# A change to a kernel

A Trainium2 kernel in raw Bass. Each change is traced through the code before it is run; then its result is given, and at the end why.

## The inputs

From the reference program:

~~~python
D_MODEL = 1024
BATCH = 1
SEQ = 256
DEPTH = 1
EPS = 1e-6
CONV_WIDTH = 4
N_BRANCHES = 3
GMLP_WIDTH = D_MODEL
GMLP_GROUPS = 8
GMLP_GROUP_DIM = GMLP_WIDTH // GMLP_GROUPS
GMLP_CHUNK = 128
LRU_WIDTH = D_MODEL
LRU_HEADS = 8
LRU_HEAD_DIM = LRU_WIDTH // LRU_HEADS
LRU_C = 8.0
SSD_WIDTH = D_MODEL
SSD_HEAD_DIM = 64
SSD_HEADS = SSD_WIDTH // SSD_HEAD_DIM
SSD_GROUPS = 4
SSD_HEADS_PER_GROUP = SSD_HEADS // SSD_GROUPS
SSD_STATE = 128
SSD_CHUNK = 128
SSD_CONV_DIM = SSD_WIDTH + 2 * SSD_GROUPS * SSD_STATE
MLP_HIDDEN = 4 * D_MODEL
GMLP_IN = 2 * GMLP_WIDTH
LRU_IN = 2 * LRU_WIDTH
SSD_IN = SSD_WIDTH + SSD_CONV_DIM + SSD_HEADS
GATE_IN = N_BRANCHES * D_MODEL
D_IN = GMLP_IN + LRU_IN + SSD_IN + GATE_IN
SPLIT_POINTS = (GMLP_IN,
                GMLP_IN + LRU_IN,
                GMLP_IN + LRU_IN + SSD_WIDTH,
                GMLP_IN + LRU_IN + SSD_WIDTH + SSD_CONV_DIM,
                GMLP_IN + LRU_IN + SSD_IN)
HEAD_DIM = 64
ATT_HEADS = 8
D_FF = 2816
def setup_inputs(seed=0):
    out = dict(first_inputs(seed))
    for name, value in second_inputs(seed + 1).items():
        if name != "x":
            out[name + "_2"] = value
    return out
def setup_inputs(seed=0):
    import zlib
    import numpy as np
    out = dict(_drawn_inputs(seed))
    spreads = {}
    factors = {'lru_b_r': 8.0,
     'lru_b_i': 6.653,
     'rwkv_w2_2': 2.798,
     'rwkv_k_k_2': 2.768,
     'rwkv_lnx_w_2': 3.679,
     'rwkv_lnx_b_2': 22.2,
     'ffn2_post_g_2': 3.543,
     'attn_out_g_2': 2.824,
     'rwkv_r_k_2': 2.892}
    for name, (base, spread) in spreads.items():
        noise = np.random.default_rng([zlib.crc32(name.encode()), seed]).standard_normal(out[name].shape)
        drawn = base * np.exp(spread * noise) if base else spread * noise
        out[name] = __import__('jax').numpy.asarray(drawn.astype(out[name].dtype))
    for name, factor in factors.items():
        out[name] = (out[name] * factor).astype(out[name].dtype)
    return out
~~~

## The kernel

This version passes the check below. Parts that the changes do not touch are left out, as marked.

~~~python
from contextlib import ExitStack
import numpy as np
import concourse.bass as bass
from concourse import mybir
F32 = mybir.dt.float32
F32R = mybir.dt.float32r
ALU = mybir.AluOpType
ACT = mybir.ActivationFunctionType
AX_X = mybir.AxisListType.X
P = 128
T = 256
D = 1024
# ... lines 13 to 15 left out
RING = 4
# ... lines 17 to 23 left out
HD = 64
AB = 4
RC = 64
NRC = T // RC
# ... lines 28 to 45 left out
        self.name, self.dram, self.first, self.n = name, dram, first, n
# ... lines 47 to 55 left out
    def seg(name, dram, first, n, operand, kt=KB):
# ... lines 57 to 100 left out
def tiles(eng, n, peel=False):
    first = 1 if peel else 0
    for i in range(first * RING):
        yield i, i % RING, i // RING
    groups = n // RING - first
    if groups > 1:
        with eng.Fori(first, first + groups) as q:
            for j in range(RING):
                yield q * RING + j, j, q
        done = n // RING * RING
    else:
        done = first * RING
    for i in range(done, n):
        yield i, i % RING, i // RING
# ... lines 115 to 119 left out
    def do(self, ins):
        ins.then_inc(self.sem, 1)
        self.n += 1
    def settle(self, back=0):
        self.eng.wait_ge(self.sem, self.n - back)
SMALL_EVENTS = (
    "x_in consts_in lru_w_in step_v step_a sq rms_mm rms_sqrt hi_ready lo_ready tiles_used evacuated "
    "act_out op_ready zeroed ssd_silu conv_done rs_col_mm dt_mm rs_ready sp_z sp_exp sp_ln sp_u adt acs_mm acs "
    "ds_exp xs_tr xs_ev b_tr b_ev cb_mm cbm xdec st_mm st_ev rb_mm e_min e_exp ex_exp mt ce y_mm y_ev "
    "yz gn_sq gn_mm gn_sqrt gn_done "
    "v_sum_mm v_cent v_sq v_var_mm v_sqrt v_scaled v_norm v_tr v_ev gws mix_mm mix_ev "
    "merged lru_conv ri_mm ri_sig lru_at lru_q lru_sqrt lru_done ssd_done "
    "hid_t hid_w "
    "x_final "
# ... lines 134 to 140 stand in the diff
    k = Kit()
    k.nc = nc
    def sb(name, shape, dtype=F32):
        return ctx.enter_context(nc.sbuf_tensor(name, shape, dtype))
    k.raw = sb("raw_ring", [P, RING, TILE])
    k.whi = sb("weight_hi", [P, RING, TILE], F32R)
    k.wlo = sb("weight_lo", [P, RING, TILE], F32R)
# ... lines 148 to 150 left out
    k.ident = sb("ident", [P, P])
    k.tri = sb("tri", [P, P])
    k.blk = sb("block_ones", [P, P])
# ... lines 154 to 164 left out
    k.arena = sb("arena", [P, arena_floats + 6 * KB * T])
# ... lines 166 to 171 left out
    k.slots = [ctx.enter_context(nc.psum_tensor(f"product{i}", [P, 512], F32)) for i in range(RING)]
    k.bank = [ctx.enter_context(nc.psum_tensor(f"bank{i}", [P, 512], F32)) for i in range(4)]
    k.half_bank = [k.bank, k.slots]
    k.landed = [ctx.enter_context(nc.semaphore(f"landed{i}")) for i in range(RING)]
    k.s = {name: ctx.enter_context(nc.semaphore(name)) for name in SMALL_EVENTS}
    k.segs = {g.name: g for g in plan()}
    k.total = sum(g.n for g in k.segs.values())
# ... lines 179 to 183 left out
    for name, _, buf in OPERANDS:
# ... lines 185 to 190 left out
    def region(start, blocks, width=T):
        return k.arena[:, start:start + blocks * width].rearrange("p (b t) -> p b t", b=blocks)
# ... lines 193 to 231 left out
    k.stack = sb("stacked_identity", [P, RC])
    k.us = region(0, 15)
# ... lines 234 to 237 left out
    k.kk = region(6144, 4)
    k.reset = k.arena[:, 20000:21024]
    k.bv = region(1024, 4)
    k.y_att = region(10784, 4)
    k.ia = region(11808, 8)
    k.lc = region(13856, 8)
    k.lx = region(15904, 8)
    k.en = region(17952, 8)
    k.kd = region(20000, 8)
    tail = arena_floats
    k.cbaq = k.arena[:, tail + 4096:tail + 12288].rearrange("p (w d b t) -> p w d b t", w=4, d=2, b=AB)
    k.att_v = region(tail, NCH, 512)
    k.att_s = region(tail + 1024, 2, 512)
# ... lines 251 to 266 stand in the diff
def col(k, name, b=0):
    c = COLS[name] + b
    return k.cols[:, c:c + 1]
class Small:
    def __init__(self, k):
# ... lines 272 to 292 left out
def sync_program(k, sp, a, out):
    for seg in k.segs.values():
        w = seg.kt * P
        for i, j, _ in tiles(sp, seg.n, peel=seg.start == 0):
            slot = (seg.start + j) % RING
            if seg.start or not isinstance(i, int) or i >= RING:
                sp.wait_ge(k.s["lo_ready"], i + (seg.start - RING + 1))
            src = a[seg.dram][at(sp, i + seg.first), :, :].rearrange("o p n -> p (o n)")
            sp.dma_start(k.raw[:, slot, 0:w], src).then_inc(k.landed[slot], 16)
    sp.wait_ge(k.s["out_done"], 1)
# ... lines 303 to 312 stand in the diff
    mm = k.nc.tensor.matmul
    for i, j, _ in tiles(pe, seg.n, peel=seg.start == 0):
        slot = (seg.start + j) % RING
        pe.wait_ge(k.s["lo_ready"], i + (seg.start + 1))
        if seg.start or not isinstance(i, int) or i >= RING:
            pe.wait_ge(k.s["evacuated"], i + (seg.start - RING + 1))
        w_hi, w_lo, ps = k.whi[:, slot, :], k.wlo[:, slot, :], k.slots[slot][:, 0:T]
# ... lines 320 to 327 left out
def column_sums(k, src, blocks, bank, weights=None):
    for b in range(blocks):
        last = k.nc.tensor.matmul(bank, (weights or k.ones)[:], src[:, b, :], start=b == 0, stop=b == blocks - 1)
    return last
def tensor_program(k, pe):
    s, mm, c = k.s, k.nc.tensor.matmul, Small(k)
    pe.wait_ge(s["consts_in"], 16 * CONST_DMAS)
    norms = [0]
    def rms_sums(src):
        norms[0] += 1
        pe.wait_ge(s["sq"], 2 * norms[0])
        column_sums(k, src, KB, k.bank[0][:, 0:T]).then_inc(s["rms_mm"], 1)
# ... lines 340 to 343 left out
        last = mm(k.bank[1][:, ch:ch + 1], k.rs[:, ch * P:(ch + 1) * P], k.ident[:, 0:1], start=True, stop=True)
    last.then_inc(s["rs_col_mm"], 1)
    op = k.made["hn"]
    for ch in range(NCH):
        tok = slice(ch * P, (ch + 1) * P)
# ... lines 349 to 358 left out
    mm(k.bank[1][:, 32:64], k.ones[:], c.adt, start=True, stop=True).then_inc(s["acs_mm"], 1)
# ... lines 360 to 370 left out
        last = k.nc.tensor.transpose(k.bank[2][:, g * P:(g + 1) * P], k.xc[:, 8 + g, 0:P], k.ident[:])
    last.then_inc(s["b_tr"], 1)
    for ch in range(NCH):
# ... lines 374 to 377 left out
        for g in range(GROUPS):
            tok = slice(ch * P, (ch + 1) * P)
# ... lines 380 to 449 left out
    for b in range(KB):
# ... lines 451 to 453 left out
        mm(k.bank[2 + b % 2][:, T:512], k.wi[:, b, :], k.xb[:, b, :], start=True, stop=True).then_inc(s["ri_mm"], 1)
# ... lines 455 to 460 left out
    for c1 in range(UP_CHUNKS):
# ... lines 462 to 468 left out
        for c1 in range(len(FF2_CHUNKS)):
# ... lines 470 to 477 left out
    def lora(which, src, banks, half=None):
        rows = slice(0, P) if half is None else slice(64 * half, 64 * half + 64)
# ... lines 480 to 486 left out
    lora(0, k.us[:, 12, :], k.bank[2:4], 1).then_inc(s["w_mm"], 1)
# ... lines 488 to 490 left out
    lora(1, k.us[:, 13, :], k.bank[2:4], 1).then_inc(s["a_mm"], 1)
    pe.wait_ge(s["rope_in"], 48)
    pe.wait_ge(s["evacuated"], k.segs["qkv"].start + 12)
    for b in range(8):
        last = mm(k.slots[b // 2][:, (b % 2) * T:(b % 2 + 1) * T], k.pre[:, 2, 0:P], k.qkv[:, b, :],
                  start=True, stop=True)
# ... lines 497 to 500 left out
    lora(2, k.us[:, 14, :], k.bank[0:2]).then_inc(s["g_mm"], 1)
    s4 = k.slots
    def by_head(out, lhs, rhs, start=True, stop=True):
        for rows in (slice(0, HD), slice(HD, P)):
            last = mm(out[rows], lhs[rows], rhs[rows], start=start, stop=stop)
        return last
# ... lines 507 to 523 left out
    for h in range(ATT_HEADS):
# ... lines 525 to 540 left out
        if h == 1:
            pe.wait_ge(s["kk_sq"], 1)
            for b in range(AB):
                last = mm(k.slots[b // 2][:, (b % 2) * T:(b % 2 + 1) * T], k.blk[:], k.en[:, b, :],
                          start=True, stop=True)
            last.then_inc(s["kk_mm"], 1)
        if h == 4:
            pe.wait_ge(s["kk_sqrt"], 1)
            pe.wait_ge(s["lw_scan"], 1)
            for c in range(NRC):
                for b in range(AB):
# ... lines 552 to 558 stand in the diff
            last = k.nc.tensor.transpose(k.slots[b // 2][:, (b % 2) * T + ch * P:(b % 2) * T + (ch + 1) * P],
                                         k.att_o[:, ch, b * P:(b + 1) * P], k.ident[:])
# ... lines 561 to 656 stand in the diff
        pe.wait_ge(s["y_norm"], n + 1)
        for b in range(AB):
            for c in chunks:
                last = by_head(s4[b // 2][:, (b % 2) * T + c * RC:(b % 2) * T + (c + 1) * RC], k.ytok[:, c, b, :],
                               k.stack[:])
    last.then_inc(s["y_fm"], 1)
    dense(k, pe, "out_2")
    rms_sums(k.sq)
    ffn("ffn2")
def vector_evacuate(k, v, name, write, first=0, last=None):
    seg = k.segs[name]
    last = seg.n if last is None else last
    for i, j, q in tiles(v, last - first):
        slot = (seg.start + first + j) % RING
        v.wait_ge(k.s["tiles_used"], i + (seg.start + first + 1))
        write(i + first, i + (seg.start + first), j, q, k.slots[slot][:, 0:T])
def vector_to_scalar(k, v, name, first=0, last=None):
    base = k.act_before[name]
    def write(i, t, j, q, product):
        if base or not isinstance(i, int) or i >= RING:
            v.wait_ge(k.s["act_out"], i + (base - RING + 1))
# ... lines 678 to 680 left out
def make_operand(k, v, steps, name, first, src, scalar=None):
    op = k.made[name]
    if op.free:
        v.wait_ge(k.s["tiles_used"], op.free)
    n = len(src)
    for b in range(n + 1):
        if b < n:
            hi = op.hi[:, first + b, :]
            if scalar is None:
                steps.do(k.nc.vector.tensor_copy(hi, src[b]))
            else:
                steps.do(k.nc.vector.tensor_scalar(hi, src[b], scalar(b), None, ALU.mult))
        if b > 0:
            steps.settle(1 if b < n else 0)
            hi, lo = op.hi[:, first + b - 1, :].bitcast(F32), op.lo[:, first + b - 1, :]
            if scalar is None:
                ins = k.nc.vector.tensor_tensor(lo, src[b - 1], hi, ALU.subtract)
            else:
                ins = k.nc.vector.scalar_tensor_tensor(lo, src[b - 1], scalar(b - 1), hi, ALU.mult, ALU.subtract)
            ins.then_inc(k.s["op_ready"], 1)
def vector_rms(k, v, steps, sem, value, dst=None):
# ... lines 702 to 704 left out
def conv(k, v, steps, src, dst, blocks, w, bias, n_blocks):
    for tap in range(4):
        for b in blocks:
            x, wt = src[:, b, tap:tap + T], col(k, w, tap * n_blocks + b)
# ... lines 709 to 713 left out
def gated_sum(k, v, gate, first=False):
    def write(i, t, j, q, product):
# ... lines 716 to 719 left out
        if not first:
            v.wait_ge(k.s["evacuated"], t + 1)
            k.nc.vector.tensor_tensor(m, m, g, ALU.add).then_inc(k.s["merged"], 1)
    return write
def vector_program(k, v):
    s, c, nv = k.s, Small(k), k.nc.vector
    st = Steps(v, s["step_v"])
# ... lines 727 to 815 left out
    nv.tensor_tensor(k.xdec.rearrange("p (h q) -> p h q", h=16), k.xdt[:, 0, :].rearrange("p (h q) -> p h q", h=16),
                     c.ds.unsqueeze(2).to_broadcast([P, 16, 64]), ALU.mult).then_inc(s["xdec"], 1)
    for ch in range(NCH):
        v.wait_ge(s["cb_mm"], ch + 1)
        nv.tensor_tensor(k.cbm[:, ch * 4:ch * 4 + 4, :], k.bank[3 - ch][:].rearrange("p (g t) -> p g t", g=4),
                         k.tri[:].unsqueeze(1).to_broadcast([P, 4, P]), ALU.mult).then_inc(s["cbm"], 1)
# ... lines 822 to 831 left out
    def y_out(b):
        v.wait_ge(s["y_mm"], 2 * b + 2)
        nv.scalar_tensor_tensor(k.xc[:, b, :], k.xc[:, b, :], col(k, "ssd_d", b), k.bank[2 + b % 2][:, 0:T],
                                ALU.mult, ALU.add).then_inc(s["y_ev"], 1)
# ... lines 836 to 870 left out
    for half in range(2):
        h4 = slice(4 * half, 4 * half + 4)
# ... lines 873 to 884 left out
    for n in range(4):
        v.wait_ge(s["mix_mm"], n + 1)
        two = slice(2 * n, 2 * n + 2)
        nv.tensor_tensor(k.gmix[:].rearrange("p (g c t) -> p g c t", g=2, c=NCH),
                         k.bank[n % 2][:].rearrange("p (g c t) -> p g c t", g=2, c=NCH),
                         k.bs[:, two, :].unsqueeze(2).to_broadcast([P, 2, NCH, P]), ALU.add).then_inc(s["mix_ev"], 1)
# ... lines 891 to 900 left out
    def lru(half):
        h4 = slice(4 * half, 4 * half + 4)
# ... lines 903 to 926 left out
    def add_to(dst, first=False):
# ... lines 928 to 935 left out
    def accumulate(name, dst, first=False):
        if not first:
            v.wait_ge(s["evacuated"], k.segs[name].start)
        vector_evacuate(k, v, name, add_to(dst, first))
        v.wait_ge(s["evacuated"], k.segs[name].start + 8)
# ... lines 941 to 948 left out
    def split_hidden(op, block, base, e):
# ... lines 950 to 954 left out
        nv.tensor_tensor(lo, hid, hi.bitcast(F32), ALU.subtract).then_inc(s["op_ready"], 1)
# ... lines 956 to 973 left out
    def scaled(dst, src, name, factor=None):
# ... lines 975 to 1016 left out
    sm = k.small
# ... lines 1018 to 1026 left out
    def plain(dst, offset=0):
# ... lines 1028 to 1032 left out
    v.wait_ge(s["evacuated"], k.segs["rwkv_in"].start + 15)
# ... lines 1034 to 1052 left out
    def kk_squares():
# ... lines 1054 to 1056 left out
        nv.tensor_tensor(k.en[:, 0:4, :], k.kk[:], k.kk[:], ALU.mult).then_inc(s["kk_sq"], 1)
# ... lines 1058 to 1065 left out
    def decay_before():
        st.settle()
        nv.tensor_tensor(wide(k.lx), wide(k.lc), wide(k.lw), ALU.subtract).then_inc(s["lw_scan"], 1)
# ... lines 1069 to 1076 left out
    def kk_norm(half):
        v.wait_ge(s["kk_sqrt"], 1)
        root = wide(k.en[:, 4 + 2 * half:6 + 2 * half, :])
        st.do(nv.tensor_scalar(root, root, 1e-12, None, ALU.max))
        st.settle()
        st.do(nv.reciprocal(wide(k.en[:, 2 * half:2 * half + 2, :]), root))
    def kk_and_a():
        st.settle()
        st.do(nv.tensor_tensor(k.kk[:], k.kk[:], k.en[:, 0:4, :], ALU.mult))
        st.settle()
        v.sem_inc(s["l_ex"], 1)
# ... lines 1088 to 1093 stand in the diff
        elif h == 1:
            decay_scans()
        elif h == 2:
            decay_before()
# ... lines 1098 to 1107 stand in the diff
    for n in range(4):
        two = k.qkv[:, 2 * n:2 * n + 2, :]
        st.do(nv.tensor_tensor(two, two, bc(k.pre[:, 0, :], 2), ALU.mult))
        o = k.att_s[:, n % 2, :].rearrange("p (b t) -> p b t", b=2)
        st.do(nv.tensor_tensor(o, k.slots[n][:].rearrange("p (b t) -> p b t", b=2), bc(k.pre[:, 1, :], 2), ALU.mult))
        st.settle()
        nv.tensor_tensor(two, two, o, ALU.add).then_inc(s["rope_ev"], 1)
    v.wait_ge(s["att_in"], 16)
    def attention_probabilities(h):
# ... lines 1117 to 1120 left out
        nv.scalar_tensor_tensor(sc, k.slots[2 + h % 2][:], HD ** -0.5, wide(k.att_mask), ALU.mult,
                                ALU.add).then_inc(s["s_ev"], 1)
# ... lines 1123 to 1141 left out
    den = sm[:, 112:128].rearrange("p (h i) -> p i h", i=2)
    for it in range(NCH):
        o = k.att_o[:, it, :].rearrange("p (h q) -> p h q", h=8)
        st.do(nv.tensor_tensor(o, k.bank[it][:].rearrange("p (h q) -> p h q", h=8),
                               den[:, it, :].unsqueeze(2).to_broadcast([P, 8, 64]), ALU.mult))
    st.settle()
    sq = k.att_p.rearrange("p a b -> p (a b)")
    st.do(nv.tensor_tensor(sq, k.att_o.rearrange("p a b -> p (a b)"), k.att_o.rearrange("p a b -> p (a b)"), ALU.mult))
# ... lines 1150 to 1155 stand in the diff
    v.wait_ge(s["o_sqrt"], 1)
    st.do(nv.reciprocal(sm[:, 160:176], sm[:, 144:160]))
    st.settle()
    o = k.att_o.rearrange("p a (h q) -> p (a h) q", h=8)
    nv.tensor_tensor(o, o, sm[:, 160:176].unsqueeze(2).to_broadcast([P, 16, 64]), ALU.mult).then_inc(s["o_fin"], 1)
    v.wait_ge(s["ex_exp2"], 1)
    v.wait_ge(s["p_exp"], 1)
    v.wait_ge(s["g_mm"], 1)
    for d in range(2):
# ... lines 1165 to 1180 stand in the diff
    over4 = lambda x: x.unsqueeze(1).to_broadcast([P, 4, RC])
    stack4 = over4(k.stack[:])
    BEFORE, BEFORE_OR_SAME = 6, 7
# ... lines 1184 to 1214 stand in the diff
                                for c1 in range(256 + 32 * n, 288 + 32 * n, 8))
        wide4 = lambda x: x.unsqueeze(3).to_broadcast([P, 2, AB, RC])
        st.do(nv.tensor_reduce(mean, y, AX_X, ALU.add))
        st.settle()
        st.do(nv.tensor_scalar(mean, mean, 1.0 / HD, None, ALU.mult))
        st.settle()
        st.do(nv.tensor_tensor(y, y, wide4(mean), ALU.subtract))
        st.settle()
        st.do(nv.tensor_tensor(k.ysq, y, y, ALU.mult))
        st.settle()
        nv.tensor_reduce(var, k.ysq, AX_X, ALU.add).then_inc(s["y_sq"], 1)
        v.wait_ge(s["y_sqrt"], n + 1)
# ... lines 1227 to 1251 stand in the diff
                    v.wait_ge(s["t_ev"], 10 * j + 2 * level + h - 1)
                    nv.tensor_tensor(k.tc[:, h4(h), :], bank64(h, 1), k.tc[:, h4(h), :],
# ... lines 1254 to 1269 stand in the diff
            v.wait_ge(s["sa_mm"], 2 * j + h + 1)
            nv.tensor_copy(k.sa[:, h4(h), :], bank64(h, 0)).then_inc(s["sa_ev"], 1)
        if j + 1 < NRC:
            begin_inverse(j + 1)
            for h in range(2):
                v.wait_ge(s["ss_mm"], 2 * j + h + 1)
                w = wt[:, h4(h), chunk_of(h, j)].unsqueeze(2).to_broadcast([P, 4, RC])
# ... lines 1277 to 1284 left out
        for h in range(2):
# ... lines 1286 to 1289 left out
            ins.then_inc(s["y_taken"], 1)
    v.wait_ge(s["y_taken"], 2 * NRC)
# ... lines 1292 to 1309 left out
def scalar_segment(k, act, name, work=None, first=0, last=None, every=1):
    seg = k.segs[name]
    last = seg.n if last is None else last
# ... lines 1313 to 1318 left out
    for i, j, q in counted:
        t0 = seg.start + first + ahead
        if not isinstance(i, int) or t0 + i < k.total:
            slot = (t0 + j) % RING
            act.wait_ge(k.landed[slot], q * 16 + 16 * ((t0 + j) // RING + 1))
            if seg.start + first or not isinstance(i, int) or i >= 1:
                act.wait_ge(k.s["tiles_used"], i + (t0 - RING + 1))
            k.nc.scalar.activation(k.whi[:, slot, :], k.raw[:, slot, :], ACT.Copy).then_inc(k.s["hi_ready"], 1)
# ... lines 1327 to 1329 left out
def scalar_function(k, act, name, func, dst, bias=None, first=0):
    base = k.act_before[name]
    def work(i, j, q):
        o = dst[:, at(act, i), :].rearrange("p o t -> p (o t)")
        src = k.pre[:, (base + first + j) % RING, :]
# ... lines 1335 to 1341 left out
def scalar_program(k, act, a):
    s, c, na = k.s, Small(k), k.nc.scalar
    st = Steps(act, s["step_a"])
    f = na.activation
    act.dma_start(k.x[:], a["x"]).then_inc(s["x_in"], 16)
    for dst, name in ((k.cols[:], "cols"), (k.ones[:], "ones"), (k.ident[:], "ident"), (k.tri[:], "tri"),
                      (k.wdt[:], "w_dt"), (Small(k).dtb_alog, "dt_rows"), (k.gws, "gmlp_w"), (k.bs, "gmlp_b"),
                      (k.blk[:], "blk"), (k.stack[:], "stack")):
        act.dma_start(dst, a[name]).then_inc(s["consts_in"], 16)
    for t in range(RING - 1):
        act.wait_ge(k.landed[t], 16)
        f(k.whi[:, t, :], k.raw[:, t, :], ACT.Copy).then_inc(s["hi_ready"], 1)
    act.wait_ge(s["x_in"], 16)
    norms = [0]
    def root_mean_square(src, sq):
        for half in range(2):
            h4 = slice(4 * half, 4 * half + 4)
            f(sq[:, h4, :], src[:, h4, :], ACT.Square).then_inc(s["sq"], 1)
# ... lines 1360 to 1367 left out
    def silu(n):
        act.wait_ge(s["conv_done"], n + 1)
        h4 = slice(4 * n, 4 * n + 4)
        f(k.xc[:, h4, :], k.xc[:, h4, :], ACT.Silu).then_inc(s["ssd_silu"], 1)
# ... lines 1372 to 1388 left out
    f(k.bt, k.bank[2][:], ACT.Copy).then_inc(s["b_ev"], 1)
    for half in range(2):
        act.wait_ge(s["st_mm"], half + 1)
        f(k.state[:, half * 512:half * 512 + 512], k.bank[(1, 2)[half]][:], ACT.Copy).then_inc(s["st_ev"], 1)
# ... lines 1393 to 1405 left out
    for half in range(2):
        h4 = slice(4 * half, 4 * half + 4)
        act.wait_ge(s["v_cent"], half + 1)
        f(k.gm_sq[:, h4, :], k.v[:, h4, :], ACT.Square).then_inc(s["v_sq"], 1)
# ... lines 1410 to 1412 left out
    for b in range(KB):
        act.wait_ge(s["v_scaled"], b + 1)
        f(k.v[:, b, :], k.v[:, b, :], ACT.Identity, bias=col(k, "gmlp_ln_b", b)).then_inc(s["v_norm"], 1)
    scalar_segment(k, act, "gate_c", scalar_function(k, act, "gate_c", ACT.Sigmoid, k.g, ("b_gate", 16)))
    for n in range(4):
        act.wait_ge(s["v_tr"], n + 1)
        ch, half = n // 2, n % 2
        f(k.vt[:, ch, half * 512:half * 512 + 512], k.bank[n % 2][:], ACT.Copy).then_inc(s["v_ev"], 1)
# ... lines 1421 to 1425 left out
    for b in range(KB):
        act.wait_ge(s["ri_mm"], b + 1)
        f(k.r[:, b, :], k.bank[2 + b % 2][:, 0:T], ACT.Sigmoid, bias=col(k, "lru_b_r", b)).then_inc(s["ri_sig"], 1)
        f(k.i[:, b, :], k.bank[2 + b % 2][:, T:512], ACT.Sigmoid, bias=col(k, "lru_b_i", b)).then_inc(s["ri_sig"], 1)
# ... lines 1430 to 1437 left out
    def root(half):
        h4 = slice(4 * half, 4 * half + 4)
        act.wait_ge(s["lru_q"], half + 1)
        f(k.t[:, h4, :], k.t[:, h4, :], ACT.Sqrt).then_inc(s["lru_sqrt"], 1)
# ... lines 1442 to 1470 left out
    act.wait_ge(s["tiles_used"], k.segs["ffn1_down2"].start + 8)
# ... lines 1472 to 1480 left out
    f(k.us[:, 12, :], k.us[:, 12, :], ACT.Tanh).then_inc(s["lora_in"], 1)
    f(k.us[:, 14, :], k.us[:, 14, :], ACT.Sigmoid).then_inc(s["lora_in"], 1)
    def sigmoids(dst, mm_event, bias, event):
        act.wait_ge(s[mm_event], 1)
        for n in range(8):
            f(dst[:, n, :], k.bank[n // 2][:, (n % 2) * T:(n % 2 + 1) * T], ACT.Sigmoid,
              bias=col(k, bias, n)).then_inc(s[event], 1)
# ... lines 1488 to 1493 left out
        last = f(k.gout[:, 2 * n:2 * n + 2, :], k.bank[n][:].rearrange("p (b t) -> p b t", b=2), ACT.Copy)
    last.then_inc(s["g_ev"], 1)
    for ch in range(NCH):
        act.wait_ge(s["vt_tr"], ch + 1)
        f(k.att_v[:, ch, :], k.slots[ch][:], ACT.Copy).then_inc(s["vt_ev"], 1)
    sm = k.small
    for h in range(ATT_HEADS):
# ... lines 1501 to 1514 left out
        if h == 5:
            act.wait_ge(s["v_tok_mm"], 1)
            for n in range(2):
                f(k.vtok[:, 2 * n:2 * n + 2].rearrange("p c b v -> p (c b v)"), k.slots[n][:],
                  ACT.Copy).then_inc(s["v_tok_ev"], 1)
    act.wait_ge(s["l_ex"], 1)
    f(k.en, k.lc, ACT.Exp, scale=-1.0).then_inc(s["n_exp"], 1)
    f(k.lx, k.lx, ACT.Exp).then_inc(s["ex_exp2"], 1)
    act.wait_ge(s["n_exp"], 1)
    f(k.lc, k.lc, ACT.Exp).then_inc(s["p_exp"], 1)
    act.wait_ge(s["o_sq"], 1)
    f(sm[:, 144:160], sm[:, 128:144], ACT.Sqrt, bias=k.eps[:, 0:1], scale=1.0 / HD).then_inc(s["o_sqrt"], 1)
    bank64 = lambda h, n: k.half_bank[h][n][:, 0:4 * RC].rearrange("p (u t) -> p u t", u=4)
    def y_root(n):
        c0 = 256 + 32 * n
# ... lines 1530 to 1545 stand in the diff
                    f(k.xs[:, 4 * h:4 * h + 4, :], bank64(h, 3), ACT.Copy).then_inc(s["x_ev"], 1)
            if j == NRC - 1 and level == 2:
                y_root(0)
    y_root(1)
    scalar_segment(k, act, "out_2")
    next_norm(k.f)
    ffn("ffn2")
def second_constants():
# ... lines 1554 to 1565 left out
    for d in range(2):
        before = (s < r) if d == 0 else (s > r)
        levels = [before & (s // (2 << n) == r // (2 << n)) & (s >> n != r >> n) for n in range(6)]
        by_direction += levels + [before, before | (s == r)]
    masks = np.concatenate([np.tile(np.asarray(m, np.float32), (2, 1)) for m in by_direction], axis=1)
    return {
# ... lines 1572 to 1575 left out
        "stack": np.tile(np.eye(RC, dtype=np.float32), (2, 1)),
    }
def build_program(nc, a, out):
    with ExitStack() as ctx:
# ... lines 1580 to 1582 left out
        def _(sp):
            sync_program(k, sp, a, out)
        @block.gpsimd
        def _(pool):
            gpsimd_program(k, pool)
        @block.scalar
        def _(act):
            scalar_program(k, act, a)
        @block.vector
        def _(v):
            vector_program(k, v)
        @block.tensor
        def _(pe):
            tensor_program(k, pe)
def weight_tiles(w):
    rows, cols = w.shape
# ... lines 1599 to 1658 left out
~~~

## The check

Each version is built for the chip and then run in the instruction-level simulator with its race detector on. The run must end, and the outputs must be finite and agree with the reference within bounds. A version can fail by a data race, a semaphore race, a deadlock, NaN or inf, wrong values, a read of memory that it has not written, or a refusal by the build. The simulator fills memory that was never written with NaN and refuses most reads of bytes that still belong to an earlier tile.

## Change 1, to the kernel above

~~~diff
--- before.py
+++ after.py
@@ -134,7 +134,7 @@
     "rope_in att_in rwkv_in masks_in shifted lora_in w_mm w_sig a_mm a_sig g_mm g_ev kk_sq kk_mm kk_sqrt "
     "lw_scan l_ex ex_exp2 n_exp p_exp bonus_in bonus_mm rope_mm rope_ev "
     "vt_tr vt_ev s_mm s_ev s_red s_exp p_tr p_ev o_mm o_sq o_sqrt o_fin o_tr "
-    "v_tok_mm v_tok_ev cbaq_made gb_mm gc_mm gb_ev gc_ev y_taken tok_tr tok_ev zn u_mm uc_ev t_mm t_ev tt_mm tt_ev bonus_ev "
+    "v_tok_mm v_tok_ev cbaq_made z_made za_made zq_made z_cleared gb_mm gc_mm gb_ev gc_ev y_taken tok_tr tok_ev zn u_mm uc_ev zu_ev ztt t_mm t_ev tt_mm tt_ev bonus_ev "
     "x_mm x_ev sa_mm sa_ev yy_mm yy_ev ss_mm ss_ev y_sq y_sqrt y_norm y_fm out_done"
 ).split()
 def allocate(nc, ctx):
@@ -251,16 +251,19 @@
     k.att_p = region(tail + 2048, 2, 512)
     k.att_o = region(tail + 3072, NCH, 512)
     k.att_mask = region(22048, 2)
-    unit = lambda n: region(11808 + 512 * n, 8, RC)
+    units = lambda start, width: region(start, 8, width)
     k.vtok = k.arena[:, 4096:5120].rearrange("p (c b v) -> p c b v", b=AB, c=NRC)
     k.masks = k.arena[:, 5120:6144]
     k.levels = k.masks.rearrange("p (d m t) -> p d m t", d=2, m=8)
+    k.zc, k.zb, k.za, k.zq = units(6144, P), units(0, P), units(2048, P), units(7712, P)
+    k.ysq = k.arena[:, 7168:7680].rearrange("p (c b v) -> p c b v", b=AB, c=2)
     k.ytok = k.arena[:, 8736:9760].rearrange("p (c b v) -> p c b v", b=AB, c=NRC)
-    k.ysq = k.arena[:, 9760:10272].rearrange("p (c b v) -> p c b v", b=AB, c=2)
-    k.nt, k.tc, k.ttc, k.uc, k.xs, k.sa, k.st, k.aac, k.aqc, k.aqb = (unit(n) for n in range(10))
-    k.zn = [unit(10), unit(11)]
-    k.tok = k.arena[:, 17952:18976].rearrange("p (n u f) -> p n u f", n=2, u=8)
-    k.bonus = k.kk
+    k.xs, k.sa = units(9760, RC), units(10272, RC)
+    k.st, k.nt, k.tc, k.ttc = (units(11808 + 512 * n, RC) for n in range(4))
+    k.ztt, k.uc, k.zu, k.zn = units(13856, P), units(14880, RC), units(15392, P), units(16416, P)
+    k.zaac, k.zaqc, k.zaqb = (units(17440 + 1024 * n, P) for n in range(3))
+    k.ctok, k.btok = units(20512, P), units(21536, P)
+    k.bonus = region(tail + 4096, 4)
     k.yf = region(7712, 4)
     k.lora = k.arena[:, tail + 10240:tail + 11776].rearrange("p (w n) -> p w n", w=3)
     return k
@@ -303,10 +306,18 @@
     sp.dma_start(out, k.x[:]).then_inc(k.s["x_in"], 16)
     sp.wait_ge(k.s["x_in"], 32)
 def gpsimd_program(k, pool):
-    for t, slot, _ in tiles(pool, k.total):
-        pool.wait_ge(k.s["hi_ready"], t + 1)
-        k.nc.gpsimd.tensor_tensor(k.wlo[:, slot, :], k.raw[:, slot, :], k.whi[:, slot, :].bitcast(F32),
-                                  ALU.subtract).then_inc(k.s["lo_ready"], 1)
+    def low_parts(first, last):
+        for i, j, _ in tiles(pool, last - first):
+            slot = (first + j) % RING
+            pool.wait_ge(k.s["hi_ready"], i + (first + 1))
+            k.nc.gpsimd.tensor_tensor(k.wlo[:, slot, :], k.raw[:, slot, :], k.whi[:, slot, :].bitcast(F32),
+                                      ALU.subtract).then_inc(k.s["lo_ready"], 1)
+    before_rwkv = k.segs["out_2"].start + RING - 1
+    low_parts(0, before_rwkv)
+    pool.wait_ge(k.s["cbaq_made"], 1)
+    for z in (k.zn, k.zaac, k.zaqc, k.zaqb, k.zu):
+        k.nc.gpsimd.memset(z, 0.0).then_inc(k.s["z_cleared"], 1)
+    low_parts(before_rwkv, k.total)
 def dense(k, pe, name):
     seg = k.segs[name]
     op = k.made[seg.operand]
@@ -552,7 +563,14 @@
                     last = by_head(s4[c // 2][:, (c % 2) * T + b * RC:(c % 2) * T + (b + 1) * RC],
                                    k.us[:, 8 + b, c * RC:(c + 1) * RC], k.stack[:])
             last.then_inc(s["v_tok_mm"], 1)
-    pe.wait_ge(s["v_tok_ev"], 2)
+        if h == 5:
+            pe.wait_ge(s["v_tok_ev"], 2)
+            pe.wait_ge(s["bonus_in"], 1)
+            for b in range(AB):
+                last = mm(s4[b // 2][:, (b % 2) * T:(b % 2 + 1) * T], k.blk[:], k.bonus[:, b, :],
+                          start=True, stop=True)
+            last.then_inc(s["bonus_mm"], 1)
+    pe.wait_ge(s["bonus_ev"], 2)
     pe.wait_ge(s["o_fin"], 1)
     for b in range(AB):
         for ch in range(NCH):
@@ -561,96 +579,93 @@
     last.then_inc(s["o_tr"], 1)
     def block_chunk(u, j):
         return u % 4, (j if u < 4 else NRC - 1 - j)
-    def products(name, n, bank, j):
+    def products(name, z, bank, j):
         for h in range(2):
             for u in range(4 * h, 4 * h + 4):
                 b, c = block_chunk(u, j)
-                tok = slice(c * RC, (c + 1) * RC)
-                last = by_head(k.half_bank[h][bank][:, (u % 4) * P:(u % 4 + 1) * P].rearrange("p (w t) -> p w t", w=2),
-                               k.cbaq[:, n, h, b, tok], k.cbaq[:, 2:4, h, b, tok])
+                last = mm(k.half_bank[h][bank][:, (u % 4) * P:(u % 4 + 1) * P].rearrange("p (w t) -> p w t", w=2),
+                          z[:, u, :], k.cbaq[:, 2:4, h, b, c * RC:(c + 1) * RC], start=True, stop=True)
             last.then_inc(s[name], 1)
     def per_unit(h, bank, lhs, rhs):
         for u in range(4 * h, 4 * h + 4):
-            last = by_head(k.half_bank[h][bank][:, (u % 4) * RC:(u % 4 + 1) * RC], lhs[:, u, :], rhs(u))
+            last = mm(k.half_bank[h][bank][:, (u % 4) * RC:(u % 4 + 1) * RC], lhs[:, u, :], rhs(u),
+                      start=True, stop=True)
         return last
-    pe.wait_ge(s["cbaq_made"], 1)
-    products("gb_mm", 1, 3, 0)
+    pe.wait_ge(s["z_made"], 2)
+    products("gb_mm", k.zb, 3, 0)
     for j in range(NRC):
         for h in range(2):
             if j:
                 pe.wait_ge(s["sa_ev"], 2 * j)
             pe.wait_ge(s["zn"], 12 * j + h + 1)
-            per_unit(h, 0, k.zn[0], lambda u: k.stack[:]).then_inc(s["u_mm"], 1)
+            per_unit(h, 0, k.zn, lambda u: k.stack[:]).then_inc(s["u_mm"], 1)
         if j:
             pe.wait_ge(s["ss_ev"], 2 * j)
-        products("gc_mm", 0, 1, j)
+        products("gc_mm", k.zc, 1, j)
         if j:
             pe.wait_ge(s["y_taken"], 2 * j)
-        for h in range(2):
-            for n in range(2):
+        for n, z in enumerate((k.zc, k.zb)):
+            for h in range(2):
+                if n == 1:
+                    pe.wait_ge(s["tok_ev"], 4 * j + h + 1)
                 for u in range(4 * h, 4 * h + 4):
-                    b, c = block_chunk(u, j)
-                    last = by_head(k.half_bank[h][2][:, n * T + (u % 4) * RC:n * T + (u % 4 + 1) * RC],
-                                   k.cbaq[:, n, h, b, c * RC:(c + 1) * RC], k.stack[:])
-            last.then_inc(s["tok_tr"], 1)
+                    last = k.nc.tensor.transpose(k.half_bank[h][2][:, (u % 4) * P:(u % 4 + 1) * P], z[:, u, :],
+                                                 k.ident[:])
+                last.then_inc(s["tok_tr"], 1)
         for level in range(1, 6):
             for h in range(2):
                 pe.wait_ge(s["zn"], 12 * j + 2 * level + h + 1)
                 pe.wait_ge(s["t_ev"], 10 * j + 2 * level + h - 1)
-                per_unit(h, 0, k.zn[level % 2], lambda u: k.tc[:, u, :]).then_inc(s["u_mm"], 1)
+                per_unit(h, 0, k.zn, lambda u: k.tc[:, u, :]).then_inc(s["u_mm"], 1)
             if level == 5:
                 if j:
+                    pe.wait_ge(s["za_made"], j)
                     pe.wait_ge(s["ss_ev"], 2 * j)
                 for h in range(2):
                     pe.wait_ge(s["gb_ev"], 2 * j + h + 1)
-                    if j == 0:
-                        pe.wait_ge(s["bonus_ev"], h + 1)
                     for u in range(4 * h, 4 * h + 4):
                         b, c = block_chunk(u, j)
                         o = k.half_bank[h][3][:, (u % 4) * RC:(u % 4 + 1) * RC]
                         if j:
-                            by_head(o, k.cbaq[:, 2, h, b, c * RC:(c + 1) * RC], k.st[:, u, :], True, False)
-                        last = by_head(o, k.aac[:, u, :], k.vtok[:, c, b, :], j == 0, True)
+                            mm(o, k.za[:, u, :], k.st[:, u, :], start=True, stop=False)
+                        last = mm(o, k.zaac[:, u, :], k.vtok[:, c, b, :], start=j == 0, stop=True)
                     last.then_inc(s["x_mm"], 1)
             for h in range(2):
-                pe.wait_ge(s["tt_ev"], 12 * j + 2 * level + h - 1)
+                pe.wait_ge(s["ztt"], 12 * j + 2 * level + h - 1)
                 if level == 1:
                     pe.wait_ge(s["gc_ev"], 2 * j + h + 1)
-                    pe.wait_ge(s["tok_ev"], 2 * j + h + 1)
-                pe.wait_ge(s["uc_ev"], 10 * j + 2 * level + h - 1)
+                    pe.wait_ge(s["tok_ev"], 4 * j + h + 3)
                 if level < 5:
-                    per_unit(h, 1, k.ttc, lambda u: k.uc[:, u, :]).then_inc(s["t_mm"], 1)
-                per_unit(h, 2, k.uc, lambda u: k.ttc[:, u, :]).then_inc(s["tt_mm"], 1)
-            if j == 0 and level == 2:
-                pe.wait_ge(s["bonus_in"], 1)
-                pe.wait_ge(s["gb_ev"], 2)
-                for h in range(2):
-                    for b in (2 * h, 2 * h + 1):
-                        last = mm(k.half_bank[h][3][:, (b % 2) * T:(b % 2 + 1) * T], k.blk[:], k.bonus[:, b, :],
-                                  start=True, stop=True)
-                    last.then_inc(s["bonus_mm"], 1)
+                    pe.wait_ge(s["uc_ev"], 8 * j + 2 * level + h - 1)
+                    per_unit(h, 1, k.ztt, lambda u: k.uc[:, u, :]).then_inc(s["t_mm"], 1)
+                pe.wait_ge(s["zu_ev"], 10 * j + 2 * level + h - 1)
+                pe.wait_ge(s["tt_ev"], 12 * j + 2 * level + h - 1)
+                per_unit(h, 2, k.zu, lambda u: k.ttc[:, u, :]).then_inc(s["tt_mm"], 1)
         for h in range(2):
-            pe.wait_ge(s["tt_ev"], 12 * j + h + 11)
+            pe.wait_ge(s["ztt"], 12 * j + h + 11)
             pe.wait_ge(s["x_ev"], 2 * j + h + 1)
-            per_unit(h, 0, k.ttc, lambda u: k.xs[:, u, :]).then_inc(s["sa_mm"], 1)
+            per_unit(h, 0, k.ztt, lambda u: k.xs[:, u, :]).then_inc(s["sa_mm"], 1)
         if j + 1 < NRC:
-            products("gb_mm", 1, 3, j + 1)
+            pe.wait_ge(s["z_made"], 2 * j + 4)
+            products("gb_mm", k.zb, 3, j + 1)
         for h in range(2):
             pe.wait_ge(s["sa_ev"], 2 * j + h + 1)
             for u in range(4 * h, 4 * h + 4):
                 b, c = block_chunk(u, j)
                 o = k.half_bank[h][1][:, (u % 4) * RC:(u % 4 + 1) * RC]
-                by_head(o, k.tok[:, 0, u, :], k.vtok[:, c, b, :], True, False)
-                last = by_head(o, k.tok[:, 1, u, :], k.sa[:, u, :], False, True)
+                mm(o, k.ctok[:, u, :], k.vtok[:, c, b, :], start=True, stop=False)
+                last = mm(o, k.btok[:, u, :], k.sa[:, u, :], start=False, stop=True)
             last.then_inc(s["ss_mm"], 1)
+        if j:
+            pe.wait_ge(s["zq_made"], j)
         for h in range(2):
             for u in range(4 * h, 4 * h + 4):
                 b, c = block_chunk(u, j)
                 o = k.half_bank[h][2][:, (u % 4) * RC:(u % 4 + 1) * RC]
-                by_head(o, k.aqc[:, u, :], k.vtok[:, c, b, :], True, False)
+                mm(o, k.zaqc[:, u, :], k.vtok[:, c, b, :], start=True, stop=False)
                 if j:
-                    by_head(o, k.cbaq[:, 3, h, b, c * RC:(c + 1) * RC], k.st[:, u, :], False, False)
-                last = by_head(o, k.aqb[:, u, :], k.sa[:, u, :], False, True)
+                    mm(o, k.zq[:, u, :], k.st[:, u, :], start=False, stop=False)
+                last = mm(o, k.zaqb[:, u, :], k.sa[:, u, :], start=False, stop=True)
             last.then_inc(s["yy_mm"], 1)
     pe.wait_ge(s["y_taken"], 2 * NRC)
     for n, chunks in enumerate(((1, 2), (0, 3))):
@@ -1088,6 +1103,20 @@
         for d in range(2):
             st.do(nv.scalar_tensor_tensor(k.ia[:, 4 * d:4 * d + 4, :], k.ia[:, 4 * d:4 * d + 4, :], -1.0, k.kk[:],
                                           ALU.mult, ALU.mult))
+    def bonus():
+        st.settle()
+        st.do(nv.tensor_tensor(k.bonus[:], k.kd[:, 0:4, :], k.kd[:, 4:8, :], ALU.add))
+        st.settle()
+        for b in range(AB):
+            st.do(nv.tensor_scalar(k.bonus[:, b, :], k.bonus[:, b, :], col(k, "rwkv_r_k_2", b), 0.5,
+                                   ALU.mult, ALU.mult))
+        st.settle()
+        nv.tensor_tensor(k.bonus[:], k.bonus[:], k.us[:, 0:4, :], ALU.mult).then_inc(s["bonus_in"], 1)
+    def bonus_values():
+        v.wait_ge(s["bonus_mm"], 1)
+        for n in range(2):
+            nv.tensor_tensor(k.bv[:, 2 * n:2 * n + 2, :], k.slots[n][:].rearrange("p (b t) -> p b t", b=2),
+                             k.us[:, 8 + 2 * n:10 + 2 * n, :], ALU.mult).then_inc(s["bonus_ev"], 1)
     def rwkv_inputs(h):
         if h == 0:
             kk_squares()
@@ -1098,10 +1127,15 @@
         elif h == 3:
             directed_keys(0)
             directed_keys(1)
-        elif h < 6:
-            kk_norm(h - 4)
+        elif h == 4:
+            kk_norm(0)
+            bonus()
+        elif h == 5:
+            kk_norm(1)
         elif h == 6:
             kk_and_a()
+        elif h == 8:
+            bonus_values()
     v.wait_ge(s["rope_in"], 48)
     bc = lambda x, n: x.unsqueeze(1).to_broadcast([P, n, x.shape[-1]])
     v.wait_ge(s["rope_mm"], 4)
@@ -1150,6 +1184,7 @@
     st.settle()
     nv.tensor_reduce(sm[:, 128:144], sq.rearrange("p (g q) -> p g q", q=64), AX_X, ALU.add).then_inc(s["o_sq"], 1)
     v.wait_ge(s["n_exp"], 1)
+    v.wait_ge(s["bonus_mm"], 1)
     c_, b_, a_, q_ = (k.cbaq[:, n].rearrange("p d b t -> p (d b) t") for n in range(4))
     st.do(nv.tensor_tensor(c_, k.kd[:], k.en[:], ALU.mult))
     st.do(nv.tensor_tensor(b_, k.ia[:], k.en[:], ALU.mult))
@@ -1165,16 +1200,16 @@
         d4 = slice(4 * d, 4 * d + 4)
         st.do(nv.tensor_tensor(a_[:, d4, :], k.kk[:], k.lx[:, d4, :], ALU.mult))
         st.do(nv.tensor_tensor(q_[:, d4, :], k.us[:, 0:4, :], k.lc[:, d4, :], ALU.mult))
+    wt = sm[:, 176:208].rearrange("p (u c) -> p u c", u=8)
+    for d, at_end in ((0, RC - 1), (1, 0)):
+        st.do(nv.tensor_copy(wt[:, 4 * d:4 * d + 4, :],
+                             k.lc[:, 4 * d:4 * d + 4, :].rearrange("p b (c t) -> p b c t", c=NRC)[:, :, :, at_end]))
     st.settle()
     v.sem_inc(s["cbaq_made"], 1)
     v.wait_ge(s["o_tr"], 1)
     for b in range(AB):
         st.do(nv.tensor_scalar(k.y_att[:, b, :], k.slots[b // 2][:, (b % 2) * T:(b % 2 + 1) * T],
                                col(k, "attn_out_g_2", b), None, ALU.mult))
-    wt = sm[:, 176:208].rearrange("p (u c) -> p u c", u=8)
-    for d, at_end in ((0, RC - 1), (1, 0)):
-        st.do(nv.tensor_copy(wt[:, 4 * d:4 * d + 4, :],
-                             k.lc[:, 4 * d:4 * d + 4, :].rearrange("p b (c t) -> p b c t", c=NRC)[:, :, :, at_end]))
     v.wait_ge(s["masks_in"], 32)
     st.settle()
     h4 = lambda h: slice(4 * h, 4 * h + 4)
@@ -1184,31 +1219,45 @@
     bank64 = lambda h, n: k.half_bank[h][n][:, 0:4 * RC].rearrange("p (u t) -> p u t", u=4)
     bank128 = lambda h, n: k.half_bank[h][n][:].rearrange("p (u w t) -> p u w t", u=4, w=2)
     chunk_of = lambda h, j: j if h == 0 else NRC - 1 - j
+    blk2 = k.blk[:].rearrange("p (h t) -> p h t", h=2)
+    def spread_inputs(z, n, j):
+        for h in range(2):
+            c1 = chunk_of(h, j)
+            dst, src = z[:, h4(h), :], k.cbaq[:, n, h, :, c1 * RC:(c1 + 1) * RC]
+            last = nv.tensor_tensor(dst.rearrange("p n (h t) -> p n h t", h=2),
+                                    src.unsqueeze(2).to_broadcast([P, 4, 2, RC]),
+                                    blk2.unsqueeze(1).to_broadcast([P, 4, 2, RC]), ALU.mult)
+            if h == 0:
+                st.do(last)
+        return last
+    def on_diagonal(dst, h, src, other, op):
+        for g in range(2):
+            rows = slice(HD * g, HD * g + HD)
+            last = nv.tensor_tensor(dst[rows, h4(h), HD * g:HD * g + HD], src[rows], other[rows], op)
+            if g == 0:
+                st.do(last)
+        return last
     def masked(dst, src, h, mask):
-        return nv.tensor_tensor(dst[:, h4(h), :], src, over4(k.levels[:, h, mask]), ALU.mult)
+        return on_diagonal(dst, h, src, over4(k.levels[:, h, mask]), ALU.mult)
     def level_part(j, level, h):
-        masked(k.zn[level % 2], k.nt[:, h4(h), :], h, level).then_inc(s["zn"], 1)
+        masked(k.zn, k.nt[:, h4(h), :], h, level).then_inc(s["zn"], 1)
     def begin_inverse(j):
         for h in range(2):
             v.wait_ge(s["gb_mm"], 2 * j + h + 1)
-            st.do(masked(k.nt, bank128(h, 3)[:, :, 0, :], h, BEFORE))
+            st.do(nv.tensor_tensor(k.nt[:, h4(h), :], bank128(h, 3)[:, :, 0, :], over4(k.levels[:, h, BEFORE]),
+                                   ALU.mult))
         for h in range(2):
-            st.settle(1 - h)
+            st.settle()
             level_part(j, 0, h)
         for h in range(2):
+            st.do(nv.tensor_tensor(k.ttc[:, h4(h), :], k.nt[:, h4(h), :], over4(k.levels[:, h, 0]), ALU.mult))
+        ident4 = k.ident[:].unsqueeze(1).to_broadcast([P, 4, P])
+        for h in range(2):
             v.wait_ge(s["zn"], 12 * j + h + 1)
-            nv.tensor_tensor(k.ttc[:, h4(h), :], k.zn[0][:, h4(h), :], stack4, ALU.add).then_inc(s["tt_ev"], 1)
-    def bonus():
-        st.do(nv.tensor_tensor(k.kd[:, 0:4, :], k.kd[:, 0:4, :], k.kd[:, 4:8, :], ALU.add))
-        st.settle()
-        for b in range(AB):
-            st.do(nv.tensor_scalar(k.kd[:, b, :], k.kd[:, b, :], col(k, "rwkv_r_k_2", b), 0.5, ALU.mult, ALU.mult))
-        st.settle()
-        nv.tensor_tensor(k.bonus[:], k.kd[:, 0:4, :], k.us[:, 0:4, :], ALU.mult).then_inc(s["bonus_in"], 1)
-    def bonus_values(h):
-        v.wait_ge(s["bonus_mm"], h + 1)
-        nv.tensor_tensor(k.bv[:, 2 * h:2 * h + 2, :], k.half_bank[h][3][:].rearrange("p (b t) -> p b t", b=2),
-                         k.us[:, 8 + 2 * h:10 + 2 * h, :], ALU.mult).then_inc(s["bonus_ev"], 1)
+            nv.tensor_tensor(k.ztt[:, h4(h), :], k.zn[:, h4(h), :], ident4, ALU.add).then_inc(s["ztt"], 1)
+        st.settle()
+        for h in range(2):
+            nv.tensor_tensor(k.ttc[:, h4(h), :], k.ttc[:, h4(h), :], stack4, ALU.add).then_inc(s["tt_ev"], 1)
     def y_norm(n):
         y = (k.ytok[:, 1:3], k.ytok[:, 0:4:3])[n]
         mean, var, root, inv = (sm[:, c1:c1 + 8].rearrange("p (c b) -> p c b", c=2)
@@ -1227,25 +1276,37 @@
         st.do(nv.reciprocal(inv, root))
         st.settle()
         nv.tensor_tensor(y, y, wide4(inv), ALU.mult).then_inc(s["y_norm"], 1)
+    spread_inputs(k.zc, 0, 0).then_inc(s["z_made"], 1)
+    spread_inputs(k.zb, 1, 0).then_inc(s["z_made"], 1)
+    v.wait_ge(s["z_cleared"], 5)
     begin_inverse(0)
     for j in range(NRC):
         for h in range(2):
             v.wait_ge(s["u_mm"], 12 * j + h + 1)
             nv.tensor_tensor(k.tc[:, h4(h), :], bank64(h, 0), stack4, ALU.add).then_inc(s["t_ev"], 1)
         for h in range(2):
+            v.wait_ge(s["ztt"], 12 * j + h + 1)
             level_part(j, 1, h)
         for h in range(2):
             v.wait_ge(s["gc_mm"], 2 * j + h + 1)
-            st.do(masked(k.aac, bank128(h, 1)[:, :, 0, :], h, BEFORE))
-            masked(k.aqc, bank128(h, 1)[:, :, 1, :], h, BEFORE_OR_SAME).then_inc(s["gc_ev"], 1)
-        for h in range(2):
-            masked(k.aqb, bank128(h, 3)[:, :, 1, :], h, BEFORE_OR_SAME).then_inc(s["gb_ev"], 1)
+            st.do(masked(k.zaac, bank128(h, 1)[:, :, 0, :], h, BEFORE))
+            masked(k.zaqc, bank128(h, 1)[:, :, 1, :], h, BEFORE_OR_SAME).then_inc(s["gc_ev"], 1)
         for level in range(1, 6):
             if level < 5:
                 for h in range(2):
-                    v.wait_ge(s["u_mm"], 12 * j + 2 * level + h - 1)
-                    v.wait_ge(s["tt_ev"], 12 * j + h + 1)
+                    v.wait_ge(s["u_mm"], 12 * j + 2 * level + h + 1)
                     level_part(j, level + 1, h)
+            if level == 1:
+                for h in range(2):
+                    masked(k.zaqb, bank128(h, 3)[:, :, 1, :], h, BEFORE_OR_SAME).then_inc(s["gb_ev"], 1)
+            elif level == 2 and j:
+                spread_inputs(k.za, 2, j).then_inc(s["za_made"], 1)
+            elif level in (3, 4) and j + 1 < NRC:
+                v.wait_ge(s["tok_tr"], 4 * j + 4)
+                n = level - 3
+                spread_inputs((k.zc, k.zb)[n], n, j + 1).then_inc(s["z_made"], 1)
+            elif level == 5 and j:
+                spread_inputs(k.zq, 3, j).then_inc(s["zq_made"], 1)
             for h in range(2):
                 if level < 5:
                     v.wait_ge(s["t_mm"], 8 * j + 2 * level + h - 1)
@@ -1254,16 +1315,12 @@
                                      ALU.add).then_inc(s["t_ev"], 1)
                 v.wait_ge(s["tt_mm"], 10 * j + 2 * level + h - 1)
                 v.wait_ge(s["tt_ev"], 12 * j + 2 * level + h - 1)
+                on_diagonal(k.ztt, h, bank64(h, 2), k.ttc[:, h4(h), :], ALU.add).then_inc(s["ztt"], 1)
+                v.wait_ge(s["ztt"], 12 * j + 2 * level + h + 1)
                 nv.tensor_tensor(k.ttc[:, h4(h), :], bank64(h, 2), k.ttc[:, h4(h), :],
                                  ALU.add).then_inc(s["tt_ev"], 1)
-            if j == 0:
-                if level == 1:
-                    bonus()
-                elif level == 2:
-                    make_operand(k, v, st, "y_mix", 0, [k.y_att[:, b, :] for b in range(AB)])
-                elif level == 3:
-                    bonus_values(0)
-                    bonus_values(1)
+            if j == 0 and level == 2:
+                make_operand(k, v, st, "y_mix", 0, [k.y_att[:, b, :] for b in range(AB)])
             if j == NRC - 1 and level == 2:
                 y_norm(0)
         for h in range(2):
@@ -1530,16 +1587,23 @@
         act.wait_ge(s["y_sq"], n + 1)
         f(sm[:, c0 + 16:c0 + 24], sm[:, c0 + 8:c0 + 16], ACT.Sqrt, bias=k.eps[:, 1:2],
           scale=1.0 / HD).then_inc(s["y_sqrt"], 1)
-    act.wait_ge(s["cbaq_made"], 1)
+    act.wait_ge(s["z_cleared"], 5)
     for j in range(NRC):
-        for h in range(2):
-            act.wait_ge(s["tok_tr"], 2 * j + h + 1)
-            f(k.tok[:, :, 4 * h:4 * h + 4, :], k.half_bank[h][2][:].rearrange("p (n u t) -> p n u t", n=2, u=4),
-              ACT.Copy).then_inc(s["tok_ev"], 1)
+        for n, tok in enumerate((k.ctok, k.btok)):
+            for h in range(2):
+                act.wait_ge(s["tok_tr"], 4 * j + 2 * n + h + 1)
+                f(tok[:, 4 * h:4 * h + 4, :], k.half_bank[h][2][:].rearrange("p (u t) -> p u t", u=4),
+                  ACT.Copy).then_inc(s["tok_ev"], 1)
         for level in range(1, 6):
             for h in range(2):
+                h4 = slice(4 * h, 4 * h + 4)
                 act.wait_ge(s["u_mm"], 12 * j + 2 * level + h + 1)
-                f(k.uc[:, 4 * h:4 * h + 4, :], bank64(h, 0), ACT.Copy).then_inc(s["uc_ev"], 1)
+                if level < 5:
+                    f(k.uc[:, h4, :], bank64(h, 0), ACT.Copy).then_inc(s["uc_ev"], 1)
+                for g in range(2):
+                    rows = slice(HD * g, HD * g + HD)
+                    last = f(k.zu[rows, h4, HD * g:HD * g + HD], bank64(h, 0)[rows], ACT.Copy)
+                last.then_inc(s["zu_ev"], 1)
             if level == 5:
                 for h in range(2):
                     act.wait_ge(s["x_mm"], 2 * j + h + 1)
~~~

### Trace

1. Hunks in order.
- Semaphores: adds z_made, za_made, zq_made, z_cleared, zu_ev, ztt.
- Layout: new [8,128] buffers zc, zb, za, zq, ztt, zu, zn, zaac, zaqc, zaqb, ctok, btok; moves ysq, xs, sa, st, nt, tc, ttc, uc; bonus goes to tail+4096.
- Pool: low parts split at out_2.start+3, five memsets between.
- PE: bonus_mm moves to head 5, slots 0 and 1. `by_head` pairs become full 128-row matmuls. Transposes fill bank 2 twice.
- DVE: bonus moves to rwkv_inputs 4 and 8; wt moves up; spread_inputs and on_diagonal are added; level waits change.
- ACT: ctok and btok copies, and diagonal copies to zu.

2. Layout. 8*128 = 1024 floats. zb 0-1024, za 2048-3072, zc 6144-7168, ysq 7168-7680, zq 7712-8736, ytok 8736-9760, xs 9760-10272, sa 10272-10784, y_att 10784-11808, st/nt/tc/ttc 11808-13856, ztt to 14880, uc to 15392, zu to 16416, zn to 17440, zaac/zaqc/zaqb to 20512, ctok to 21536, btok to 22560. They are disjoint among themselves. zq shares bytes with yf, whose accesses are not printed; its role as the y operand belongs after `y_fm`. bv 1024-2048, vtok 4096-5120 and masks to 6144 are untouched.

3. Old tenants. zb covers us blocks 0-3, whose DVE readers, bonus and `q_`, precede the settle. zc covers kk, last read by `a_`, also settled. za covers us 8-11, read by v_tok_mm and by bonus_values on DVE; za is first written at j=1, level 2. btok covers half of att_mask, whose reader increments s_ev inside attention, long before. The g output (gout) is still live, so it should not lie in those reused areas.

4. Do the Pool memsets overtake a reader of lc, lx, en, kd? `q_`, `a_`, `c_`, `b_` and the moved wt copies all go through `st.do`, then `st.settle()`, then `v.sem_inc(s["cbaq_made"], 1)`. ACT's exps were awaited by n_exp, ex_exp2 and p_exp. Pool waits for cbaq_made, which closes it; the wt move was needed because wt reads lc and zu overlays lc.

5. Can Pool stall? The first part needs hi_ready = out_2.start+3. ACT starts with RING-1 = 3 tiles and runs three ahead, so that count exists before `scalar_segment(k, act, "out_2")`. Tile t keeps slot `(first + j) % RING` and wait i+first+1 = t+1. PE needs no later low part before out_2. No cycle appears.

6. Early bonus. DVE writes bonus (tail+4096..5120) from kd and us 0-3. This overlays cbaq index 0, but `c_` waits for bonus_mm first. kd is left intact for `c_`. PE waits v_tok_ev 2 before overwriting slots 0 and 1, and o_tr waits bonus_ev 2. Score banks are slots 2 and 3. One dependence remains: bonus_values runs only if rwkv_inputs is called with h=8; that call site is left out. Likewise ACT's order before its head-5 copies is left out, so the PE wait inside head 5 cannot be fully checked.

7. spread_inputs. For zb, src [P,4,64] is broadcast to [P,4,2,64] and multiplied by block_ones viewed [P,2,64]. Thus z[p,(g,t)] is nonzero only when p is in block g. `z.T @ cbaq` then gives exactly the two former by_head results. The h=0 instruction only increments step_v; z_made comes from h=1. The Trainium skill states VectorE's queue is strict FIFO and does not run more than one datapath instruction past the pipeline drain, so the later increment follows the earlier write.

8. First inverse, j=0. gb_mm reaches 1,2; nt is written, settled, and zn gets 1,2 on the diagonal. ztt = zn + ident gives 1,2 after waiting zn. ttc is masked, settled, then added to stack: tt_ev 1,2. zn off-diagonals are zero from memset, guarded by `v.wait_ge(s["z_cleared"], 5)`. Level 1 overwrites the now single zn only after ztt h+1 and u_mm 1,2. Both readers are closed.

9. Level counts. At j=0, level 1, PE needs zn 3,4 and t_ev 1,2; u_mm becomes 3,4. DVE then waits 3,4 (`12*j + 2*level + h + 1`) before level 2 replaces zn. At j=1, level 3, the waits are zn 19,20 and t_ev 15,16; u_mm becomes 19,20. The last, j=3 level 5, gives u_mm 47,48. Per-j totals are zn 12, ztt 12, tt_ev 12, t_ev 10, zu_ev 10, uc_ev 8, matching the multipliers. The old early zn wait allowed two buffers; the later wait covers one.

10. ztt against ttc. At level L, PE waits ztt and tt_ev at 12j+2L+h-1. DVE waits tt_mm, writes the ztt diagonal from bank 2 plus old ttc, waits ztt 12j+2L+h+1, then updates ttc. The old value is therefore read before replacement. t_mm precedes tt_mm for that h, and matmuls complete in program order, so ztt is free at its overwrite. The last ztt, 12j+11+h, feeds sa_mm; begin_inverse(j+1) follows the sa_mm waits.

11. ACT. zu is written for h from bank 0 after u_mm. PE uses zu at count 10j+2L+h-1 and reaches the next u_mm only afterwards, so neither bank 0 nor zu is overwritten under a reader. Level 5 skips uc and so does t_mm. zu's zeroes are covered by ACT's z_cleared wait.

12. Bank 2. PE transposes zc for both h (tok_tr 4j+1, 4j+2), waits tok_ev 4j+h+1 before the zb transpose, and ACT waits 4j+2n+h+1. tt_mm waits tok_ev 4j+h+3. At j=3 the last values are tok_tr 16 and tok_ev 15,16. Four 128-column fp32 outputs fill exactly one 2 KiB bank. Transposing a block-diagonal tile stays block-diagonal, so ctok and btok need no memset.

13. Bank 3 and bank 1. zaqb now reads bank 3 during level 1; x_mm waits gb_ev 2j+h+1 at level 5. gb_mm(j+1) follows x_ev. t_mm waits gc_ev. ss_ev guards gc_mm and x_mm. ACT and DVE do not meet in one bank: DVE's tc read of bank 0 precedes t_ev, which precedes the next u_mm.

14. Refilling z. At level 3 DVE waits tok_tr 4j+4, after every PE read of zc and zb for j. z_made reaches 2j+4 by level 4, the value PE awaits: 4, 6, 8. za_made and zq_made are 1,2,3 for j=1..3. zq's prior PE read is yy_mm; the y_taken step at the end of DVE's iteration is presumed to wait for it, its lines being left out. za's reader precedes sa_mm.

15. Accumulation. Each unit's o opens with start=True and is finished before the next unit's start clears the bank's bits, so the sequence is sound under the per-bank clearing that the Trainium skill describes for PSUM. At j=0 `start=j == 0` opens x; yy opens with zaqc and adds zaqb.

16. Legality. on_diagonal keeps both inputs and the output at partition 0 or 64, with one PSUM input at most. Pool touches only SBUF. Waits of PE level 5 on za_made are met at DVE level 2, so no circle forms.

17. Weighing. No fault follows from the printed lines. The riskiest new access is the single zn, closed by the u_mm wait `12*j + 2*level + h + 1` together with the ztt wait. What remains is a possible deadlock from the unseen h=8 call and the unseen ACT order at head 5. The forecast is a pass.

Verdict before the run: it passes the check (chance of passing: 80 in 100).

### Result

The version passed the check.

## Why change 1 passed

A near version failed with a data race:

~~~text
RaceCondition: Single-core race (core 0)
READ(arena) without proper synchronization with prior op WRITE(arena) which is Pool instruction #351, but this READ is only synchronized with Pool instructions through #343.
Prior Instruction I-1839 :  PL Memset out=[dt.float32@arena_set+15392:[[34880, 128], [1, 1024]]] mode=Const constant=0  update:S[z_cleared]++1
Current Instruction I-6740 : DVE TensorCopy out=[dt.float32@small_set+192:[[640, 128], [1, 16]]] in=[dt.float32@arena_set+14880:[[34880, 128], [64, 16]]]  update:S[step_v]++1
~~~

From that version to this one:

~~~diff
--- before.py
+++ after.py
@@ -640,4 +640,5 @@
                     per_unit(h, 1, k.ztt, lambda u: k.uc[:, u, :]).then_inc(s["t_mm"], 1)
                 pe.wait_ge(s["zu_ev"], 10 * j + 2 * level + h - 1)
+                pe.wait_ge(s["tt_ev"], 12 * j + 2 * level + h - 1)
                 per_unit(h, 2, k.zu, lambda u: k.ttc[:, u, :]).then_inc(s["tt_mm"], 1)
         for h in range(2):
@@ -1200,4 +1201,8 @@
         st.do(nv.tensor_tensor(a_[:, d4, :], k.kk[:], k.lx[:, d4, :], ALU.mult))
         st.do(nv.tensor_tensor(q_[:, d4, :], k.us[:, 0:4, :], k.lc[:, d4, :], ALU.mult))
+    wt = sm[:, 176:208].rearrange("p (u c) -> p u c", u=8)
+    for d, at_end in ((0, RC - 1), (1, 0)):
+        st.do(nv.tensor_copy(wt[:, 4 * d:4 * d + 4, :],
+                             k.lc[:, 4 * d:4 * d + 4, :].rearrange("p b (c t) -> p b c t", c=NRC)[:, :, :, at_end]))
     st.settle()
     v.sem_inc(s["cbaq_made"], 1)
@@ -1206,8 +1211,4 @@
         st.do(nv.tensor_scalar(k.y_att[:, b, :], k.slots[b // 2][:, (b % 2) * T:(b % 2 + 1) * T],
                                col(k, "attn_out_g_2", b), None, ALU.mult))
-    wt = sm[:, 176:208].rearrange("p (u c) -> p u c", u=8)
-    for d, at_end in ((0, RC - 1), (1, 0)):
-        st.do(nv.tensor_copy(wt[:, 4 * d:4 * d + 4, :],
-                             k.lc[:, 4 * d:4 * d + 4, :].rearrange("p b (c t) -> p b c t", c=NRC)[:, :, :, at_end]))
     v.wait_ge(s["masks_in"], 32)
     st.settle()
~~~

The easiest place to break was the first clearing of the zero-padded buffers. `k.zu` is `units(15392, P)`, floats 15392 to 16415 of the arena, over the end of `k.lc` (13856 to 15903) and the start of `k.lx`. Pool may clear it once `pool.wait_ge(k.s["cbaq_made"], 1)` passes, so every old reader must finish before `v.sem_inc(s["cbaq_made"], 1)`. Here the two `wt` copies come first, through `st.do`, and `st.settle()` waits for them.

In the near version the copies stood after the increment. The message names the pair: memset I-1839 on 15392, 1024 floats, and DVE TensorCopy I-6740, which reads 16 floats from 14880 in steps of 64. The start is 13856 + 4 * 256, so this is the `d=1` copy, and its output at `small` + 192 is the second half of `wt`. Its last read is 14880 + 15 * 64 = 15840; from the ninth on (15392), eight of the 16 fall in `zu`. Nothing ordered that read against the memset, so it could take zeros for decay factors. The moved lines remove exactly that. The rule comes from the message and the code: a release must follow the last read of the bytes it frees.

The trace in hindsight. Step 4 decided it: it ties the moved `wt` copies to `zu` lying over `lc` and to the settle before `cbaq_made`. Step 3 is false in "btok covers half of att_mask": `att_mask` is 22048 to 22559, all of it inside `btok` (21536 to 22559). Step 7 is false where it says the skill states VectorE "does not run more than one datapath instruction past the pipeline drain": the pages give strict FIFO and a drain that is no visibility fence, with unheld operations starting earlier. Guesses or left-out lines carry step 3 on `gout`, step 6 on the `h=8` call and ACT's order, and step 14 on `y_taken`. The pass shows no deadlock at these places in the simulator and leaves the chip open.

To carry over. When another engine is made to clear a buffer laid over old data, compute the byte range of every late strided read of the old tensor and check that each is settled before the semaphore that releases the clear.
